# A change to a kernel

A Trainium2 kernel in raw Bass. Each change is traced through the code before it is run; then its result is given, and at the end why.

## The inputs

From the reference program:

~~~python
D_MODEL = 1024
BATCH = 1
SEQ = 512
DEPTH = 1
N_HEADS = 16
HEAD_DIM = 64
N_KV = 4
GROUP = N_HEADS // N_KV
ROPE_DIM = HEAD_DIM // 4
ROPE_THETA = 500000.0
CMP_BLOCK = 32
CMP_STRIDE = 16
CMP_HIDDEN = 4 * HEAD_DIM
SEL_BLOCK = 64
SEL_TOPK = 16
WINDOW = 512
Q_BLOCK = 128
CONV_DIM = D_MODEL
CONV_WIDTH = 31
D_FF = ((8 * D_MODEL // 3 + 255) // 256) * 256
EPS = 1e-6
SPLIT_SIZES = [N_HEADS * HEAD_DIM] + [N_KV * HEAD_DIM] * 6 + [3 * N_HEADS, CONV_DIM, CONV_DIM, D_MODEL, D_MODEL]
IN_COLS = sum(SPLIT_SIZES)
_first_inputs = first_inputs
_narrow_inputs = first_inputs
POOL_WINDOWS = (2, 4, 8, 16)
N_POOL_GROUPS = 4
POOL_WIDTH = D_MODEL // 2
POOL_GROUP = POOL_WIDTH // N_POOL_GROUPS
POOL_OUT_GROUP = D_MODEL // N_POOL_GROUPS
DN_HEADS = 8
DN_HEAD_DIM = 128
DN_WIDTH = DN_HEADS * DN_HEAD_DIM
CONV_K = 4
CHUNK = 64
D_FF_2 = 4 * D_MODEL
PLE_DIM = 256
LN_EPS = 1e-5
RMS_EPS = 1e-6
L2_EPS = 1e-6
DEEPNORM_ALPHA = (2.0 * DEPTH) ** 0.25
QKV_WIDTH = 3 * DN_WIDTH
def setup_inputs(seed=0):
    out = dict(first_inputs(seed))
    for name, value in second_inputs(seed + 1).items():
        if name != "x":
            out[name + "_2"] = value
    for name, value in third_inputs(seed + 2).items():
        if name != "x":
            out[name + "_3"] = value
    return out
def setup_inputs(seed=0):
    import zlib
    import numpy as np
    out = dict(_drawn_inputs(seed))
    spreads = {}
    factors = {'g_mix_3': 2.69, 'g_pe_3': 19.821, 'sinks_3': 4.763, 'rel_bias_3': 4.497}
    for name, (base, spread) in spreads.items():
        noise = np.random.default_rng([zlib.crc32(name.encode()), seed]).standard_normal(out[name].shape)
        drawn = base * np.exp(spread * noise) if base else spread * noise
        out[name] = __import__('jax').numpy.asarray(drawn.astype(out[name].dtype))
    for name, factor in factors.items():
        out[name] = (out[name] * factor).astype(out[name].dtype)
    return out
~~~

## The kernel

This version passes the check below. Parts that the changes do not touch are left out, as marked.

~~~python
import math
from contextlib import ExitStack
import numpy as np
import concourse.bass as bass
from concourse import mybir
F32 = mybir.dt.float32
F32R = mybir.dt.float32r
I32 = mybir.dt.int32
ALU = mybir.AluOpType
ACT = mybir.ActivationFunctionType
AX = mybir.AxisListType
P = 128
S = 512
D = 1024
KT = D // P
TT = S // P
NH, DH, NKV = 16, 64, 4
# ... lines 18 to 21 left out
NCMP = 31
DFF1 = 2816
NSLICE1 = DFF1 // P
NEG = -1.0e30
# ... lines 26 to 35 left out
    first, count, n = {}, {}, 0
# ... lines 37 to 42 left out
    at, n = {}, 0
    for name, k in named:
        at[name] = n
        n += k
    return at, n
COLS = {
# ... lines 49 to 54 left out
CONSTS = {
# ... lines 56 to 68 left out
        at = CONSTS[block][0][name]
# ... lines 70 to 85 left out
    first = (m % 2 == 1) & (k == m - 1)
# ... lines 87 to 99 left out
def build(nc, t, out, blocks=(1, 2, 3)):
    ctx = ExitStack()
    FIRST, COUNT, LAST, n_units = plan(blocks)
    with ctx:
        def sb(name, shape, dt=F32):
            return ctx.enter_context(nc.sbuf_tensor(name, shape, dt))
        def sem(name):
            return ctx.enter_context(nc.semaphore(name))
        psum = ctx.enter_context(nc.psum_tensor("bank", [P, 8 * 512], F32))
        bank = [psum[:, 512 * i:512 * i + 512] for i in range(8)]
        raw = sb("raw", [P, 2, 1024])
        w_hi = sb("w_hi", [P, 2, KT, P], F32R)
        w_lo = sb("w_lo", [P, 2, KT, P], F32R)
        X = sb("X", [P, KT, S])
        with nc.sbuf_tensor("act_f", [P, 4 * KT * S], F32) as act_f:
# ... lines 115 to 117 left out
        MASKS = 2 * P + TT * NCMP
        with nc.sbuf_tensor("mask_r", [P, MASKS], F32R) as mask_r:
# ... lines 120 to 123 left out
        tmp = sb("tmp", [P, 4, S])
        stat = sb("stat", [P, 2, S])
        HI, LO = (act[:, 0, 0], act[:, 1, 0]), (act[:, 0, 1], act[:, 1, 1])
        A, B = 0, 1
        def col(block, name, i=0, n=1):
            return cols[:, bass.ds(COLS[block][0][name] + i, n)]
        def const(block, name, n=1, i=0):
            at = CONSTS[block][0][name] + i
            return cst[:, at:at + n]
        ident, ones = const(1, "ident", 128), const(1, "ones", 128)
        IDENT_R, CAUSAL_R, CMP_MASK_R = mask_r[:, 0:P], mask_r[:, P:2 * P], mask_r[:, 2 * P:MASKS]
# ... lines 135 to 140 left out
        at = [MASKS]
        def region(n):
            a = at[0]
            at[0] += n
            assert at[0] <= BIG, at[0]
            return big[:, a:a + n]
# ... lines 147 to 150 left out
        V_TOK = region(5 * TT * P).rearrange("p (u t f) -> p u t f", u=5, t=TT)
# ... lines 152 to 160 left out
        O_TOK = region(2 * S).rearrange("p (b q n) -> p b q n", b=2, q=TT)
# ... lines 162 to 164 left out
        CMP_FACTOR = region(8).rearrange("p (b q) -> p b q", b=2)
        MX = region(16).rearrange("p (b k) -> p b k", b=2)
        SUMS = region(8).rearrange("p (b k) -> p b k", b=4)
        FACTOR = region(2)
        HID = stat.rearrange("p a t -> p (a t)")[:, 0:4 * 124].rearrange("p (m c n) -> p m c n", m=2, c=2)
        at[0] = 0
# ... lines 171 to 179 left out
        WIN = region(2 * (S + 16)).rearrange("p (c t) -> p c t", t=S + 16)
        BA = region(TT * 16).rearrange("p (q c) -> p q c", q=TT)
        at[0] = after_heads
# ... lines 183 to 185 left out
        UM, ATT, KG = ([tile4(), tile4()] for _ in range(3))
        VNEW, RHS, ST = region(P), region(P), region(P)
        XM, EG = stat[:, 0].rearrange("p (q n) -> p q n", q=TT), stat[:, 1]
        VB = tmp[:, 2:4].rearrange("p b (q n) -> p b q n", q=TT)
        spare = act_f[:, 2 * KT * S:].rearrange("p (b c t) -> p b c t", b=2, t=S)[:, :, 4:8]
# ... lines 191 to 211 stand in the diff
        w_loaded = [sem("w_loaded_even"), sem("w_loaded_odd")]
        w_hi_ready, w_lo_ready = sem("w_hi_ready"), sem("w_lo_ready")
        mm_done = sem("mm_done")
        act_read, dve_read = sem("act_read"), sem("dve_read")
        sq_ready, sq_summed, mean_ready = sem("sq_ready"), sem("sq_summed"), sem("mean_ready")
        sq_added, x_summed = sem("sq_added"), sem("x_summed")
        var_ready, rstd_ready, centered = sem("var_ready"), sem("rstd_ready"), sem("centered")
        full_made, hi_made, lo_made = sem("full_made"), sem("hi_made"), sem("lo_made")
# ... lines 220 to 223 left out
        blocks_made, hidden_sum, hidden_ready, cmp_sum, cmp_ready = (
            sem("blocks_made"), sem("hidden_sum"), sem("hidden_ready"), sem("cmp_sum"), sem("cmp_ready"))
        qk_done, neg_ready, exp_done, tr_done, pt_act, pv_done, merged = (
            sem(n) for n in ("qk_done", "neg_ready", "exp_done", "tr_done", "pt_act", "pv_done", "merged"))
        pads_zero, keys_zero, combined, o_turned = (sem(n) for n in ("pads_zero", "keys_zero", "combined", "o_turned"))
# ... lines 229 to 238 stand in the diff
        rope_sin, o_read, normed = sem("rope_sin"), sem("o_read"), sem("normed")
        masks_made = sem("masks_made")
        tok_tr, tok_kept = sem("tok_tr"), sem("tok_kept")
        chunk_ready = sem("chunk_ready")
# ... lines 243 to 260 left out
            def add(self, k, n=1):
                self[k] = self[k] + n
                return self[k]
        block = ctx.enter_context(nc.Block())
        @block.sync
        def _(sp):
# ... lines 267 to 274 left out
        def _(pool):
            if 1 in blocks:
                pool.memset(Z[:, :, 0:TAPS - 1], 0.0).then_inc(pad_cleared, 1)
            def low_half(U, u):
                pool.wait_ge(w_hi_ready, U + 1)
                pool.tensor_tensor(w_lo[:, u], raw[:, u].rearrange("p (k n) -> p k n", k=KT),
                                   w_hi[:, u].bitcast(F32), ALU.subtract).then_inc(w_lo_ready, 1)
            def low_halves(a, b):
                with pool.Fori(a // 2, b // 2) as i:
                    for u in range(2):
                        low_half(2 * i + u, u)
            def decay_arguments(h):
                rows = RB[:, h % 2].rearrange("p x (q n) -> p x q n", q=TT)
# ... lines 288 to 304 left out
            else:
                heads, end = FIRST["pool_w"], FIRST["pool_w"] + 18
# ... lines 307 to 310 left out
                low_half(heads + 1, 1)
                decay_arguments(1)
                for h in range(1, 9):
                    low_half(heads + 2 * h, 0)
# ... lines 315 to 321 stand in the diff
            def link(ins):
                ins.then_inc(act_step, 1)
                a.wait_ge(act_step, c.add("step"))
# ... lines 325 to 334 left out
            def split_hi(U, u):
                a.wait_ge(w_loaded[u], (U - u) * 8 + 16)
                a.wait_ge(mm_done, U - 1)
                a.copy(w_hi[:, u].rearrange("p k n -> p (k n)"), raw[:, u]).then_inc(w_hi_ready, 1)
# ... lines 339 to 361 left out
            def loop(name, epilogue=None):
                first, n = FIRST[name], COUNT[name]
                def two(i):
                    for u in range(2):
                        s = (first + u) % 2
                        split_hi(first + 2 * i + u + 1, 1 - s)
                        if epilogue:
                            epilogue(i, u, first + 2 * i + u, s)
                if first == 0:
                    two(0)
                with a.Fori(1 if first == 0 else 0, n // 2) as i:
                    two(i)
# ... lines 374 to 385 left out
            def token_major(name, n, dst, func=lambda k: ACT.Copy, between=lambda k: None):
                base = c["tok"]
                for k in range(n + 1):
                    if k < n:
                        U = FIRST[name] + k
                        split_hi(U + 1, (U + 1) % 2)
                        between(k)
                        a.wait_ge(mm_done, U + 1)
                        if k >= 2:
                            a.wait_ge(tok_tr, base + k - 1)
# ... lines 396 to 403 stand in the diff
                base, used = c["read"], c["dve_read"]
                def epilogue(i, u, U, s):
                    if u == 0:
                        a.wait_ge(mm_done, U + 1)
                        a.wait_ge(dve_read, used + i)
# ... lines 409 to 437 left out
            def block_1():
# ... lines 439 to 453 left out
                def pairs_of_positions():
                    a.wait_ge(roped, 2)
                    for m in range(2):
                        for g in range(NKV):
                            src = QK[(g % 2) * DH:(g % 2) * DH + DH, 12 + 2 * m + g // 2, :]
                            a.dma_start(X[0:DH, 4 * m + g, :], src).then_inc(pair_keys_in, 16)
                            a.dma_start(X[DH:P, 4 * m + g, 0:S - 1], src[:, 1:S]).then_inc(pair_keys_in, 16)
                def keys_in_halves():
                    for branch, chunk in ((0, 8), (1, 10)):
                        for parity in range(2):
                            for odd in range(2):
# ... lines 465 to 471 stand in the diff
                    U = FIRST["compress"] + k
                    split_hi(U + 1, (U + 1) % 2)
                    if k % 2:
                        m, mt = k // 4, k // 2 % 2
                        a.wait_ge(mm_done, U + 1)
# ... lines 477 to 482 left out
                for half in range(2):
                    rows = slice(half * DH, half * DH + DH)
# ... lines 485 to 497 left out
                def silus(first, end, base):
                    tables(SILU)
                    for k in range(first, end):
# ... lines 501 to 503 left out
                        a.activation(tmp[:, k % 2], Z_OUT[:, k], ACT.Silu, bias=col(1, "conv_nb", k),
                                     scale=col(1, "conv_ng", k)).then_inc(full_made, 1)
# ... lines 506 to 582 left out
            def block_2():
                load_cols(2)
                layer_norm()
                def keep(dst):
                    def epilogue(i, u, U, s):
                        a.wait_ge(mm_done, U + 1)
# ... lines 589 to 595 stand in the diff
                tables(LOG_EXP)
                a.wait_ge(sp_in, 2)
                link(a.activation(SPA, SPS, ACT.Abs))
                link(a.activation(SPU, SPA, ACT.Exp, scale=-1.0))
                link(a.activation(EXA[:, 0], col(2, "a_log", 0, 8), ACT.Exp))
# ... lines 601 to 612 left out
                for k in range(24):
# ... lines 614 to 619 left out
                    if k == 22:
                        tables(LOG_EXP)
                        a.wait_ge(l2_sum, 16)
                        a.activation(HT[:, 5:7].rearrange("p x q h -> p (x q h)"), bank[5][:, 0:64], ACT.Ln,
                                     bias=const(2, "eps")).then_inc(lr_done, 1)
# ... lines 625 to 735 left out
                def keep_gate_a(i, u, U, s):
                    gb = GATE_B2[:, bass.ds(2 * i + u, 1), :].rearrange("p a t -> p (a t)")
# ... lines 738 to 756 left out
            def block_3():
# ... lines 758 to 762 left out
                a.dma_start(HOT[0:33], t["bucket"]).then_inc(rel_in, 16)
                rstd()
                a.wait_ge(bias_sum, 1)
                a.copy(BROW[0:8], bank[5][0:8, 0:384]).then_inc(bias_kept, 1)
                a.wait_ge(bias_kept, 1)
# ... lines 768 to 797 stand in the diff
                    w = S - P * (3 - m % 4)
# ... lines 799 to 847 stand in the diff
                    loop(f"up_{q}_3")
                    if q < 3:
                        loop(f"down_{q}_3")
# ... lines 851 to 867 left out
        def _(v):
            c = Count()
            def link(ins):
                ins.then_inc(dve_step, 1)
                v.wait_ge(dve_step, c.add("step"))
# ... lines 873 to 1178 left out
            def to_operand(src, dst, k):
                v.tensor_copy(HI[dst][:, k], src).then_inc(hi_made, 1)
                v.wait_ge(hi_made, c.add("made"))
                v.tensor_tensor(LO[dst][:, k], src, HI[dst][:, k].bitcast(F32), ALU.subtract).then_inc(lo_made, 1)
# ... lines 1183 to 1407 left out
            def embed(b):
# ... lines 1409 to 1416 left out
                first, reads, used, added = FIRST[f"ple_{b}"], c["act_read"], c["dve_read"], c["added"]
                for k in range(KT):
# ... lines 1419 to 1426 left out
                    else:
                        v.wait_ge(x_added, added + k + 1)
                        add_chunk(X, k)
                if b == 3:
                    add_square(KT - 1)
                c.add("act_read", 8)
                c.add("dve_read", 8)
# ... lines 1434 to 1520 stand in the diff
                residual_add_norm("w_o_3")
                rms_norm("g_mlp", A, 3)
                for q in range(4):
                    squared_relu(f"up_{q}_3", B)
# ... lines 1525 to 1534 left out
        def _(pe):
            c = Count()
            def three(o, l_hi, l_lo, r_hi, r_lo, start, stop):
                pe.matmul(o, l_hi, r_hi, start=start, stop=False)
                pe.matmul(o, l_hi, r_lo, start=False, stop=False)
                return pe.matmul(o, l_lo, r_hi, start=False, stop=stop)
# ... lines 1541 to 1546 left out
            def unit(U, s, dst, nk=KT, made=None):
                pe.wait_ge(w_lo_ready, U + 1)
                for k in range(nk):
                    if made is not None:
                        pe.wait_ge(lo_made, made + k + 1)
                    ins = three(bank[s][:], w_hi[:, s, k], w_lo[:, s, k], HI[dst][:, k], LO[dst][:, k], k == 0, k == nk - 1)
                ins.then_inc(mm_done, 1)
# ... lines 1554 to 1556 left out
            def single(name, reader, dst, nk=KT, fresh=False):
                first, key = FIRST[name], "act_read" if reader is act_read else "dve_read"
                base = c[key]
                banks_free()
                with pe.Fori(0, COUNT[name] // 2) as i:
                    for u in range(2):
                        pe.wait_ge(reader, base + 2 * i + (u - 1 if base + u else 0))
                        unit(first + 2 * i + u, (first + u) % 2, dst, nk, c["made"] if fresh and u == 0 else None)
                c.add(key, COUNT[name])
                if fresh:
                    c.add("made", nk)
# ... lines 1568 to 1669 left out
                def gate_filler(i):
                    U, k = FA + 2 + i // KT, i % KT
                    if k == 0:
                        pe.wait_ge(w_lo_ready, U + 1)
                        pe.wait_ge(act_read, c["act_read"] + 2 + i // KT)
                    ins = three(bank[1], w_hi[:, U % 2, k], w_lo[:, U % 2, k], HI[A][:, k], LO[A][:, k], k == 0, k == KT - 1)
                    if k == KT - 1:
                        ins.then_inc(mm_done, 1)
# ... lines 1678 to 1757 left out
            def made(n):
                pe.wait_ge(lo_made, c.add("made", n))
# ... lines 1760 to 1959 left out
            def block_3():
# ... lines 1961 to 1968 left out
                for k in range(4):
                    pe.matmul(bank[2 + k][:], const(3, "turn", 128), BIAS_T[:, 2 * k:2 * k + 2], start=True, stop=True)\
                      .then_inc(bias_turned, 1)
                banks_free()
                U = FIRST["kb_3"]
                unit(U, U % 2, A)
# ... lines 1975 to 2063 stand in the diff
                    for u in range(2):
                        U, s = first + 2 * i + u, (first + u) % 2
                        pe.wait_ge(dve_read, base + 2 * i + (u - 1 if base + u else 0))
                        pe.wait_ge(w_lo_ready, U + 1)
# ... lines 2068 to 2102 left out
    q, kc, vc, ks, vs, kw, vw, ng, ua, ub, ga, gc = [units(w[:, a:b]) for a, b in zip(edges[:-1], edges[1:])]
# ... lines 2104 to 2114 left out
    pool, qkv, gz, ba, ga, gb = [units(w[:, a:b]) for a, b in zip(edges[:-1], edges[1:])]
# ... lines 2116 to 2124 left out
    qa, ka, va, qb, kb, vb, ga, gb = [units(w[:, a:b]) for a, b in zip(edges[:-1], edges[1:])]
# ... lines 2126 to 2134 left out
        at = COLS[block][0][name] + i
# ... lines 2136 to 2188 left out
~~~

## The check

Each version is built for the chip and then run in the instruction-level simulator with its race detector on. The run must end, and the outputs must be finite and agree with the reference within bounds. A version can fail by a data race, a semaphore race, a deadlock, NaN or inf, wrong values, a read of memory that it has not written, or a refusal by the build. The simulator fills memory that was never written with NaN and refuses most reads of bytes that still belong to an earlier tile.

## Change 1, to the kernel above

~~~diff
--- before.py
+++ after.py
@@ -191,21 +191,27 @@
         RB, QG = spare[:, :, 0:3], spare[:, :, 3]
         ROWS = RB[:, 1]
         head_rows = nc.dram_tensor("head_rows", (8, 3, S), F32, kind="Internal").ap() if 2 in blocks else None
-        at[0] = 0
-        QKB = region(13 * S).rearrange("p (c t) -> p c t", t=S)
-        KBD = region(2 * S).rearrange("p (g t) -> p g t", t=S)
-        V3 = region(5 * TT * P).rearrange("p (u t f) -> p u t f", u=5, t=TT)
-        GATE_B = QKB[:, 0:KT]
+        at[0] = MASKS
+        QA, QB = (region(4 * S).rearrange("p (c t) -> p c t", t=S) for _ in range(2))
+        VP = region(8 * TT * P).rearrange("p (h t f) -> p h t f", h=8, t=TT)
+        VW = region(4 * TT * P).rearrange("p (x t f) -> p x t f", x=4, t=TT)
         BIAS = region(8 * 256).rearrange("p (h n) -> p h n", h=8)
         LS = region(8 * S).rearrange("p (b a t) -> p b a t", b=2, a=TT)
         BIAS_T = LS[:, 1].rearrange("p a t -> p (a t)").rearrange("p (h n) -> p h n", h=8)
-        GATE_A = LS.rearrange("p b a t -> p (b a) t")
-        SC = region(TT * 256).rearrange("p (n k) -> p n k", n=TT)
-        P3 = SC.rearrange("p n k -> p (n k)").rearrange("p (a t) -> p a t", a=2)
-        PB = region(TT * 256).rearrange("p (n k) -> p n k", n=TT)
-        PTB = region(TT * 256).rearrange("p (n k) -> p n k", n=TT)
-        SW = region(24).rearrange("p (x n) -> p x n", x=6)
-        REL, HOT, BROW = SC[:, 0, 0:8], PB.rearrange("p n k -> p (n k)")[:, 0:384], PTB.rearrange("p n k -> p (n k)")[:, 0:384]
+        SC = region(2 * S).rearrange("p (b n k) -> p b n k", b=2, n=2)
+        P3 = SC.rearrange("p b n k -> p b (n k)")
+        PTB = region(S).rearrange("p (n k) -> p n k", n=2)
+        SW = region(16).rearrange("p (x b n) -> p x b n", x=4, b=2)
+        FREE = [region(S) for _ in range(6)]
+        GATE_TILES = FREE + [QA[:, 0], QB[:, 0], VP[:, 0].rearrange("p t f -> p (t f)"), VP[:, 1].rearrange("p t f -> p (t f)"),
+                             QA[:, 1], QB[:, 1], VP[:, 2].rearrange("p t f -> p (t f)"), VP[:, 3].rearrange("p t f -> p (t f)"),
+                             QA[:, 2], QB[:, 2]]
+        REL, HOT, BROW = SC[:, 0, 0, 0:8], FREE[4][:, 0:384], FREE[5][:, 0:384]
+        KEYS3 = act_f[:, 2 * KT * S:].rearrange("p (b c t) -> p b c t", b=2, t=S)
+        def sb_keys(h):
+            return KEYS3[:, h % 2, h // 2]
+        def sw_keys(g, parity):
+            return KEYS3[:, parity, 5 + 2 * g]
         bias_rows = nc.dram_tensor("bias_rows", (8, 384), F32, kind="Internal").ap() if 3 in blocks else None
         params_in, consts_in = sem("params_in"), sem("consts_in")
         x_in = sem("x_in")
@@ -229,10 +235,11 @@
         c_scores, c_shifted, c_exp, c_kept = (sem(n) for n in ("c_scores", "c_shifted", "c_exp", "c_kept"))
         z_ready, sp_ready, l_ready, suffixed, a_ready, pv3_done, y_kept = (
             sem(n) for n in ("z_ready", "sp_ready", "l_ready", "suffixed", "a_ready", "pv3_done", "y_kept"))
-        sw_qk, sw_kept, sw_neg, sw_exp, sw_scaled, sw_tr, sw_pt_act, sw_pt_dve, sw_pv = (
-            sem(n) for n in ("sw_qk", "sw_kept", "sw_neg", "sw_exp", "sw_scaled", "sw_tr", "sw_pt_act", "sw_pt_dve", "sw_pv"))
-        rel_in, rel_fill, bias_sum, bias_kept, bias_out, bias_in, kb_in, q_scaled, bias_turned, bias_placed = (
-            sem(n) for n in ("rel_in", "rel_fill", "bias_sum", "bias_kept", "bias_out", "bias_in", "kb_in", "q_scaled",
+        sw_qk, sw_kept, sw_neg, sw_exp, sw_scaled, sw_tr, sw_pt, sw_pv, masks_made_3, later_added, pads_zero_3, gates_open = (
+            sem(n) for n in ("sw_qk", "sw_kept", "sw_neg", "sw_exp", "sw_scaled", "sw_tr", "sw_pt", "sw_pv", "masks_made_3",
+                             "later_added", "pads_zero_3", "gates_open"))
+        rel_in, rel_fill, bias_sum, bias_kept, bias_out, bias_in, kb_in, bias_turned, bias_placed = (
+            sem(n) for n in ("rel_in", "rel_fill", "bias_sum", "bias_kept", "bias_out", "bias_in", "kb_in",
                              "bias_turned", "bias_placed"))
         pooled_mm, z_gate, gated_2, relu_made, p_in, x_added = (
             sem(n) for n in ("pooled_mm", "z_gate", "gated_2", "relu_made", "p_in", "x_added"))
@@ -315,7 +322,20 @@
                     if h + 1 < 8:
                         decay_arguments(h + 1)
                     low_half(heads + 2 * h + 1, 1)
-                low_halves(end, n_units)
+                early, late = FIRST["down_0_2"] // 2 * 2, FIRST["qk_3"] // 2 * 2
+                low_halves(end, early)
+                pool.wait_ge(mm_done, FIRST["up_0_2"])
+                for n, zeros in enumerate((VP[:, 0::2, :, DH:P], VP[:, 1::2, :, 0:DH], VW[:, 0::2, :, DH:P], VW[:, 1::2, :, 0:DH])):
+                    low_half(early + n, n % 2)
+                    pool.memset(zeros, 0.0).then_inc(pads_zero_3, 1)
+                low_halves(early + 4, late)
+                pool.wait_ge(mm_done, FIRST["ple_2"] + 6)
+                pool.wait_ge(w_lo_ready, late)
+                for n, (rows, parity, tiles) in enumerate(((slice(DH, P), 0, slice(0, 4)), (slice(DH, P), 0, slice(5, 8, 2)),
+                                                           (slice(0, DH), 1, slice(0, 4)), (slice(0, DH), 1, slice(5, 8, 2)))):
+                    pool.memset(KEYS3[rows, parity, tiles], 0.0).then_inc(pads_zero_3, 1)
+                    pool.wait_ge(pads_zero_3, 5 + n)
+                low_halves(late, n_units)
         @block.scalar
         def _(a):
             c = Count()
@@ -396,8 +416,9 @@
                         a.activation(stat[:, k % 2], bank[U % 2][:], func(k)).then_inc(act_read, 1)
                     if k >= 1:
                         a.wait_ge(tok_tr, base + k)
-                        to, n_cols = dst(k - 1)
-                        a.copy(to, bank[6 + (k - 1) % 2].rearrange("p (q n) -> p q n", q=TT)[:, :, 0:n_cols]).then_inc(tok_kept, 1)
+                        for to, which in dst(k - 1):
+                            ins = a.copy(to, bank[6 + (k - 1) % 2].rearrange("p (q n) -> p q n", q=TT)[:, :, which])
+                        ins.then_inc(tok_kept, 1)
                 c.add("read", n)
                 c.add("tok", n)
             def gate(func):
@@ -465,7 +486,7 @@
                                 to = act[parity * DH:parity * DH + DH, 1, branch, 4 * parity + odd:4 * parity + 4:2].bitcast(F32)
                                 a.dma_start(to, QK[odd * DH:odd * DH + DH, chunk:chunk + 2, :]).then_inc(keys_in, 16)
                 tables(SIGMOID)
-                token_major("token_major", 5, lambda k: (V_TOK[:, k], P),
+                token_major("token_major", 5, lambda k: [(V_TOK[:, k], slice(0, P))],
                             lambda k: ACT.Sigmoid if k == 4 else ACT.Copy, lambda k: pairs_of_positions() if k == 0 else None)
                 tables(SILU)
                 for k in range(8):
@@ -589,7 +610,7 @@
                         a.copy(dst[:, bass.ds(2 * i + u, 1), :].rearrange("p a t -> p (a t)"), bank[s][:]).then_inc(act_read, 1)
                     return epilogue
                 loop("pool_in", keep(U_POOL[:, :, 16:]))
-                token_major("beta_a", 1, lambda k: (BA, 16))
+                token_major("beta_a", 1, lambda k: [(BA, slice(0, 16))])
                 a.wait_ge(tok_kept, c["tok"])
                 tables(SIGMOID)
                 a.activation(BETA, BA[:, :, 0:8], ACT.Sigmoid).then_inc(beta_made, 1)
@@ -768,30 +789,43 @@
                 a.dma_start(bias_rows, BROW[0:8]).then_inc(bias_out, 16)
                 a.wait_ge(bias_out, 16)
                 a.dma_start(BIAS_T, bass.AP(tensor=bias_rows.tensor, offset=0, ap=[[1, P], [384, 8], [1, 256]])).then_inc(bias_in, 16)
-                def keep(i, u, U, s):
+                for k in range(12):
+                    U = FIRST["qk_3"] + k
+                    split_hi(U + 1, (U + 1) % 2)
                     a.wait_ge(mm_done, U + 1)
-                    a.copy(QKB[:, bass.ds(2 * i + u, 1), :].rearrange("p a t -> p (a t)"), bank[s][:]).then_inc(act_read, 1)
-                loop("qk_3", keep)
+                    if 4 <= k < 8:
+                        for h in range(2):
+                            rows = slice(h * DH, h * DH + DH)
+                            ins = a.copy(sb_keys(2 * (k - 4) + h)[rows], bank[U % 2][rows])
+                        ins.then_inc(act_read, 1)
+                    else:
+                        a.activation(QA[:, k] if k < 4 else QB[:, k - 8], bank[U % 2][:], ACT.Copy, scale=0.125).then_inc(act_read, 1)
                 for k in range(4):
                     a.wait_ge(bias_turned, k + 1)
                     a.copy(BIAS[:, 2 * k:2 * k + 2].rearrange("p h n -> p (h n)"), bank[2 + k][:]).then_inc(bias_placed, 1)
                 U = FIRST["kb_3"]
                 split_hi(U + 1, (U + 1) % 2)
                 a.wait_ge(mm_done, U + 1)
-                a.copy(QKB[:, 12], bank[U % 2][:]).then_inc(act_read, 1)
+                for g in range(2):
+                    rows = slice(g * DH, g * DH + DH)
+                    ins = a.copy(sw_keys(g, g)[rows], bank[U % 2][rows])
+                ins.then_inc(act_read, 1)
                 c.add("read", 13)
                 a.wait_ge(act_read, c["read"])
                 for g in range(2):
-                    for h in range(2):
-                        a.dma_start(KBD[h * DH:h * DH + DH, g, :], QKB[g * DH:g * DH + DH, 12, :]).then_inc(kb_in, 16)
-                token_major("v_3", 5, lambda k: (V3[:, k], P))
+                    here, other = slice(g * DH, g * DH + DH), slice((1 - g) * DH, (1 - g) * DH + DH)
+                    a.dma_start(sw_keys(g, 1 - g)[other], sw_keys(g, g)[here]).then_inc(kb_in, 16)
+                halves = (slice(0, DH), slice(DH, P))
+                token_major("v_3", 5, lambda k: [(VP[:, 2 * k + h, :, halves[h]], halves[h]) for h in range(2)] if k < 4 else
+                            [(VW[:, 2 * g + h, :, halves[h]], halves[g]) for g in range(2) for h in range(2)])
+                FG = FIRST["gate_a_3"]
                 def softplus_tail(m):
                     w = S - P * (3 - m % 4)
                     a.wait_ge(z_ready, m + 1)
                     if m >= 2:
                         a.wait_ge(l_ready, m - 1)
                     e = stat[:, m % 2, 0:w]
-                    link(a.activation(e, bank[2 + m % 4][:, 0:w], ACT.Abs))
+                    link(a.activation(e, bank[2 + m % 3][:, 0:w], ACT.Abs))
                     link(a.activation(e, e, ACT.Exp, scale=-1.0))
                     a.activation(e, e, ACT.Ln, bias=1.0).then_inc(sp_ready, 1)
                 def weights(m):
@@ -799,49 +833,47 @@
                     a.wait_ge(suffixed, m + 1)
                     if m >= 4:
                         a.wait_ge(pv3_done, m - 3)
-                    a.activation(tmp[:, m % 4, 0:w], bank[2 + m % 4][:, 0:w], ACT.Exp).then_inc(a_ready, 1)
+                    a.activation(tmp[:, m % 4, 0:w], bank[2 + m % 3][:, 0:w], ACT.Exp).then_inc(a_ready, 1)
+                def window_exps(w):
+                    a.wait_ge(sw_neg, w + 1)
+                    a.activation(SW[:, 3, w % 2], SW[:, 1, w % 2], ACT.Exp, bias=col(3, "sinks", w // 2))
+                    for j in range(2):
+                        s = SC[:, w % 2, j, P if w % 2 == j == 0 else 0:]
+                        ins = a.activation(s, s, ACT.Exp, bias=SW[:, 1, w % 2, j:j + 1], accum_out=SW[:, 2, w % 2, j:j + 1])
+                    ins.then_inc(sw_exp, 1)
+                def window_pt(w):
+                    a.wait_ge(sw_tr, w + 1)
+                    if w:
+                        a.wait_ge(sw_pv, w)
+                    lo = P if w % 2 == 0 else 0
+                    a.copy(PTB.rearrange("p n k -> p (n k)")[:, lo:], bank[7][:, lo:]).then_inc(sw_pt, 1)
+                def keep_gate(u):
+                    a.wait_ge(mm_done, FG + u + 1)
+                    a.copy(GATE_TILES[u], bank[1][:]).then_inc(act_read, 1)
                 tables(LOG_EXP)
-                for m in range(33):
-                    if m < 32:
-                        softplus_tail(m)
-                    if m >= 1:
-                        weights(m - 1)
-                def window_exps(h):
-                    a.wait_ge(sw_neg, h + 1)
-                    if h:
-                        a.wait_ge(sw_tr, h)
-                        a.wait_ge(sw_scaled, h)
-                    a.activation(SW[:, 4], SW[:, 2], ACT.Exp)
-                    for n in range(TT):
-                        lo = P if n == 0 else 0
-                        ins = a.activation(PB[:, n, lo:], SC[:, n, lo:], ACT.Exp, bias=SW[:, 1, n:n + 1], accum_out=SW[:, 3, n:n + 1])
-                    ins.then_inc(sw_exp, 1)
-                def window_pt(h):
-                    a.wait_ge(sw_tr, h + 1)
-                    if h:
-                        a.wait_ge(sw_pv, h)
-                    a.copy(PTB.rearrange("p n k -> p (n k)")[:, P:512], bank[4][:, P:512]).then_inc(sw_pt_act, 1)
-                for h in range(9):
-                    if h < 8:
-                        U = FIRST["gate_a_3"] + h
-                        split_hi(U + 1, (U + 1) % 2)
-                        window_exps(h)
-                        a.wait_ge(mm_done, U + 1)
-                        a.copy(GATE_A[:, h], bank[U % 2][:]).then_inc(act_read, 1)
-                    if h >= 1:
-                        window_pt(h - 1)
-                def keep_gates(i, u, U, s):
-                    ga, gb = (x[:, bass.ds(2 * i + u, 1), :].rearrange("p a t -> p (a t)") for x in (GATE_A, GATE_B))
-                    a.activation(ga, ga, ACT.Sigmoid)
-                    a.wait_ge(mm_done, U + 1)
-                    a.activation(gb, bank[s][:], ACT.Sigmoid).then_inc(act_read, 1)
-                a.wait_ge(sw_pv, 8)
+                for i in range(34):
+                    if i % 2 == 0:
+                        if 2 <= i:
+                            keep_gate(i // 2 - 1)
+                        if i < 32:
+                            split_hi(FG + i // 2 + 1, (FG + i // 2 + 1) % 2)
+                    if i < 32:
+                        softplus_tail(i)
+                    if i % 2 and i < 32:
+                        window_exps(i // 2)
+                    if 1 <= i <= 32:
+                        weights(i - 1)
+                    if i % 2 == 0 and i >= 2:
+                        window_pt(i // 2 - 1)
+                c.add("read", 16)
+                a.wait_ge(sw_pv, 16)
                 a.dma_start(P3, t["p3"]).then_inc(p_in, 16)
                 tables(SIGMOID)
-                a.wait_ge(act_read, c["read"] + 8)
-                loop("gate_b_3", keep_gates)
-                c.add("read", 16)
-                loop("up_3")
+                a.wait_ge(act_read, c["read"])
+                for n in range(8):
+                    a.activation(GATE_TILES[n], GATE_TILES[n], ACT.Sigmoid)
+                    a.activation(GATE_TILES[8 + n], GATE_TILES[8 + n], ACT.Sigmoid).then_inc(gates_open, 1)
+                    split_hi(FIRST["up_3"] + n + 1, (FIRST["up_3"] + n + 1) % 2)
                 c.add("dve_read", 8)
                 stage_with_norm("w_o_3")
                 for q in range(4):
@@ -1434,87 +1466,85 @@
                 c.add("added", 8)
             def block_3():
                 next_block(3)
-                v.memset(SC[:, 0, :], NEG).then_inc(rel_fill, 1)
+                v.memset(SC[:, 0, 0], NEG).then_inc(rel_fill, 1)
                 rms_norm("g_mix", A, 3, squares=True)
                 v.wait_ge(bias_sum, 1)
-                v.memset(SC[:, 0, 0:P], NEG).then_inc(rel_fill, 1)
-                reads = c["act_read"]
-                v.wait_ge(act_read, reads + 12)
-                v.tensor_scalar(QKB[:, 0:4], QKB[:, 0:4], 0.125, None, ALU.mult).then_inc(q_scaled, 1)
-                v.tensor_scalar(QKB[:, 8:12], QKB[:, 8:12], 0.125, None, ALU.mult).then_inc(q_scaled, 1)
+                v.memset(SC[:, 0, 0, 0:P], NEG).then_inc(rel_fill, 1)
+                v.tensor_copy(IDENT_R, ident).then_inc(masks_made_3, 1)
+                v.tensor_copy(CAUSAL_R, const(3, "mask_t", P)).then_inc(masks_made_3, 1)
                 c.add("act_read", 18)
                 def softplus(m):
                     h, st = m // 4, 3 - m % 4
                     w = S - P * st
                     v.wait_ge(sp_ready, m + 1)
                     v.wait_ge(suffixed, max(4 * (h - 1), 0))
-                    link(v.scalar_tensor_tensor(LS[:, h % 2, st, 0:w], bank[2 + m % 4][:, 0:w], 0.0, stat[:, m % 2, 0:w],
-                                                ALU.max, ALU.add))
-                    v.tensor_tensor(LS[:, h % 2, st, 0:P], LS[:, h % 2, st, 0:P], const(3, "strict", 128), ALU.mult)\
-                     .then_inc(l_ready, 1)
+                    v.scalar_tensor_tensor(LS[:, h % 2, st, 0:w], bank[2 + m % 3][:, 0:w], 0.0, stat[:, m % 2, 0:w],
+                                           ALU.max, ALU.add).then_inc(l_ready, 1)
+                def add_later(m):
+                    h, st = m // 4, 3 - m % 4
+                    w = S - P * st
+                    mine = LS[:, h % 2, st, P:w]
+                    v.wait_ge(suffixed, m + 1)
+                    v.tensor_tensor(mine, mine, LS[:, h % 2, st + 1, 0:w - P], ALU.add).then_inc(later_added, 1)
+                    v.wait_ge(later_added, 2 * h + m % 4)
+                def window_scores(w):
+                    h, b = w // 2, w % 2
+                    v.wait_ge(sw_qk, w + 1)
+                    if w >= 2:
+                        v.wait_ge(sw_tr, w - 1)
+                    if b == 0:
+                        v.tensor_tensor(SC[:, 0, 0, P:], bank[6][:, P:256], BIAS[:, h, P:], ALU.add)
+                        ins = v.tensor_tensor(SC[:, 0, 1], bank[6][:, 256:512], BIAS[:, h], ALU.add)
+                    else:
+                        ins = v.tensor_tensor(SC[:, 1], bank[6].rearrange("p (n k) -> p n k", n=2),
+                                              BIAS[:, h:h + 1].to_broadcast([P, 2, 256]), ALU.add)
+                    ins.then_inc(sw_kept, 1)
+                    v.wait_ge(sw_kept, w + 1)
+                    link(v.tensor_reduce(SW[:, 0, b], SC[:, b], AX.X, ALU.max))
+                    v.tensor_scalar(SW[:, 1, b], SW[:, 0, b], col(3, "sinks", h), -1.0, ALU.max, ALU.mult).then_inc(sw_neg, 1)
+                def window_scale(w):
+                    b = w % 2
+                    v.wait_ge(sw_exp, w + 1)
+                    link(v.tensor_tensor(SW[:, 2, b], SW[:, 2, b], SW[:, 3, b], ALU.add))
+                    link(v.reciprocal(SW[:, 2, b], SW[:, 2, b]))
+                    for j in range(2):
+                        s = SC[:, b, j, P if b == j == 0 else 0:]
+                        ins = v.tensor_scalar(s, s, SW[:, 2, b, j:j + 1], None, ALU.mult)
+                    ins.then_inc(sw_scaled, 1)
                 v.wait_ge(mm_done, FIRST["qk_3"])
                 v.wait_ge(bias_turned, 4)
-                for m in range(32 + 3):
-                    if m < 32:
-                        softplus(m)
-                    if m >= 10 and (m - 10) % 8 == 0:
-                        p = (m - 10) // 8
-                        v.wait_ge(pv3_done, 8 * p + 8)
-                        to_operand(bank[6 + p % 2][:], B, p)
-                def window_scores(h):
-                    v.wait_ge(sw_qk, h + 1)
-                    v.wait_ge(sw_exp, h)
-                    v.tensor_tensor(SC[:, 0, P:], bank[2][:, P:256], BIAS[:, h, P:], ALU.add)
-                    v.tensor_tensor(SC[:, 1], bank[2][:, 256:512], BIAS[:, h], ALU.add)
-                    link(v.tensor_tensor(SC[:, 2:4], bank[3].rearrange("p (n k) -> p n k", n=2),
-                                         BIAS[:, h:h + 1].to_broadcast([P, 2, 256]), ALU.add))
-                    link(v.tensor_reduce(SW[:, 0], SC, AX.X, ALU.max))
-                    link(v.tensor_scalar(SW[:, 0], SW[:, 0], col(3, "sinks", h), None, ALU.max))
-                    link(v.tensor_scalar(SW[:, 1], SW[:, 0], -1.0, None, ALU.mult))
-                    v.tensor_scalar(SW[:, 2], SW[:, 1], col(3, "sinks", h), None, ALU.add).then_inc(sw_neg, 1)
-                def window_scale(h):
-                    v.wait_ge(sw_exp, h + 1)
-                    link(v.tensor_tensor(SW[:, 5], SW[:, 3], SW[:, 4], ALU.add))
-                    link(v.reciprocal(SW[:, 5], SW[:, 5]))
-                    for n in range(TT):
-                        lo = P if n == 0 else 0
-                        ins = v.tensor_scalar(PB[:, n, lo:], PB[:, n, lo:], SW[:, 5, n:n + 1], None, ALU.mult)
-                    ins.then_inc(sw_scaled, 1)
-                def window_pt(h):
-                    v.wait_ge(sw_tr, h + 1)
-                    v.wait_ge(sw_pv, h)
-                    v.tensor_copy(PTB.rearrange("p n k -> p (n k)")[:, 512:], bank[5][:]).then_inc(sw_pt_dve, 1)
                 v.wait_ge(bias_placed, 4)
                 v.wait_ge(rel_fill, 2)
-                for h in range(9):
-                    if h < 8:
-                        window_scores(h)
-                    if h >= 1:
-                        window_pt(h - 1)
-                    if h < 8:
-                        window_scale(h)
-                    if h and h % 2 == 0:
-                        v.wait_ge(sw_pv, h)
-                        to_operand(bank[6 + (h - 1) // 2 % 2][:], B, 4 + (h - 1) // 2)
+                for i in range(35):
+                    if i >= 10 and (i - 10) % 8 == 0:
+                        p = (i - 10) // 8
+                        v.wait_ge(pv3_done, 8 * p + 8)
+                        to_operand(bank[5][:], B, p)
+                        v.wait_ge(sw_pv, 4 * p + 4)
+                        to_operand(bank[0][:], B, 4 + p)
+                    if i < 32:
+                        softplus(i)
+                        if i % 2:
+                            window_scale(i // 2)
+                        else:
+                            window_scores(i // 2)
+                    if 1 <= i <= 32 and (i - 1) % 4 in (1, 2):
+                        add_later(i - 1)
                 v.wait_ge(act_read, c.add("act_read", 16))
                 first, made, full, used = FIRST["up_3"], c["made"], c["full"], c["dve_read"]
-                with v.Fori(0, 4) as i:
-                    for u in range(2):
-                        n, s = 2 * i + u, (first + u) % 2
-                        ga = GATE_A[:, bass.ds(n, 1), :].rearrange("p a t -> p (a t)")
-                        gb = GATE_B[:, bass.ds(n, 1), :].rearrange("p a t -> p (a t)")
-                        hi = HI[A][:, bass.ds(n, 1), :].rearrange("p a t -> p (a t)")
-                        lo = LO[A][:, bass.ds(n, 1), :].rearrange("p a t -> p (a t)")
-                        v.wait_ge(mm_done, first + n + 1)
-                        v.wait_ge(lo_made, made + n - 1)
-                        v.tensor_tensor(tmp[:, u], bank[s][:], ga, ALU.mult)
-                        v.tensor_tensor(tmp[:, 2 + u], bank[2 + s][:], gb, ALU.mult).then_inc(dve_read, 1)
-                        v.wait_ge(dve_read, used + n + 1)
-                        v.tensor_tensor(tmp[:, u], tmp[:, u], tmp[:, 2 + u], ALU.add).then_inc(full_made, 1)
-                        v.wait_ge(full_made, full + n + 1)
-                        v.tensor_copy(hi, tmp[:, u]).then_inc(hi_made, 1)
-                        v.wait_ge(hi_made, made + n + 1)
-                        v.tensor_tensor(lo, tmp[:, u], hi.bitcast(F32), ALU.subtract).then_inc(lo_made, 1)
+                for n in range(8):
+                    s = (first + n) % 2
+                    v.wait_ge(gates_open, n + 1)
+                    v.wait_ge(mm_done, first + n + 1)
+                    v.wait_ge(lo_made, made + n - 1)
+                    v.tensor_tensor(tmp[:, n % 2], bank[s][:], GATE_TILES[n], ALU.mult)
+                    v.tensor_tensor(tmp[:, 2 + n % 2], bank[2 + s][:], GATE_TILES[8 + n], ALU.mult).then_inc(dve_read, 1)
+                    v.wait_ge(dve_read, used + n + 1)
+                    v.tensor_tensor(tmp[:, n % 2], tmp[:, n % 2], tmp[:, 2 + n % 2], ALU.add).then_inc(full_made, 1)
+                    v.wait_ge(full_made, full + n + 1)
+                    v.tensor_copy(HI[A][:, n], tmp[:, n % 2]).then_inc(hi_made, 1)
+                    v.wait_ge(hi_made, made + n + 1)
+                    v.tensor_tensor(LO[A][:, n], tmp[:, n % 2], HI[A][:, n].bitcast(F32), ALU.subtract).then_inc(lo_made, 1)
                 c.add("made", 8)
                 c.add("full", 8)
                 c.add("dve_read", 8)
@@ -1975,89 +2005,92 @@
                 c.add("act_read", 1)
                 banks_free()
                 token_major("v_3", 5)
+                FG = FIRST["gate_a_3"]
                 def scores(m):
                     h, st = m // 4, 3 - m % 4
-                    half, ch = slice((h % 2) * DH, (h % 2) * DH + DH), h // 2
-                    if m >= 4:
-                        pe.wait_ge(a_ready, m - 3)
-                    pe.matmul(bank[2 + m % 4][:, 0:S - P * st], QKB[half, 4 + ch, st * P:st * P + P], QKB[half, ch, st * P:],
-                              start=True, stop=False, skip_group_check=True).then_inc(z_ready, 1)
+                    o = bank[2 + m % 3][:, 0:S - P * st]
+                    if m >= 3:
+                        pe.wait_ge(a_ready, m - 2)
+                    pe.matmul(o, sb_keys(h)[:, st * P:st * P + P], QA[:, h // 2, st * P:],
+                              start=True, stop=False, skip_group_check=True)
+                    pe.matmul(o[:, 0:P], IDENT_R, CAUSAL_R, start=False, stop=False, skip_group_check=True).then_inc(z_ready, 1)
                 def suffix(m):
                     h, st = m // 4, 3 - m % 4
-                    o, w = bank[2 + m % 4], S - P * st
+                    o, w = bank[2 + m % 3], S - P * st
                     pe.wait_ge(l_ready, m + 1)
-                    pe.matmul(o[:, 0:P], ident, const(3, "mask_t", 128), start=False, stop=False, skip_group_check=True)
                     ins = pe.matmul(o[:, 0:w], const(3, "minus_sum", 128), LS[:, h % 2, st, 0:w], start=False, stop=st == 3,
                                     skip_group_check=True)
-                    for later in range(st + 1, TT):
-                        ins = pe.matmul(o[:, (later - st) * P:w], const(3, "minus_ones", 128), LS[:, h % 2, later, 0:S - P * later],
-                                        start=False, stop=later == TT - 1, skip_group_check=True)
+                    if st < 3:
+                        if st < 2:
+                            pe.wait_ge(later_added, 2 * h + 2 - st)
+                        ins = pe.matmul(o[:, P:w], const(3, "minus_ones", 128), LS[:, h % 2, st + 1, 0:w - P],
+                                        start=False, stop=True, skip_group_check=True)
                     ins.then_inc(suffixed, 1)
                 def values(m):
                     h, st = m // 4, 3 - m % 4
-                    if m % 8 == 0:
-                        pe.wait_ge(lo_made, c["made"] + max(h // 2 - 1, 0))
+                    if m % 8 == 0 and m:
+                        pe.wait_ge(lo_made, c["made"] + m // 4 - 1)
                     pe.wait_ge(a_ready, m + 1)
-                    o = bank[6 + h // 2 % 2][(h % 2) * DH:(h % 2) * DH + DH, st * P:]
-                    pe.matmul(o, V3[:, h // 2, st, (h % 2) * DH:(h % 2) * DH + DH], tmp[:, m % 4, 0:S - P * st],
-                              start=st == 3, stop=st == 0, skip_group_check=True).then_inc(pv3_done, 1)
+                    pe.matmul(bank[5][:, st * P:], VP[:, h, st], tmp[:, m % 4, 0:S - P * st], start=m % 8 == 0, stop=m % 8 == 7,
+                              skip_group_check=True).then_inc(pv3_done, 1)
+                def window_scores(w):
+                    h = w // 2
+                    pe.wait_ge(sw_kept, w)
+                    for j in range(2):
+                        n = 2 * (w % 2) + j
+                        lo = P if n == 0 else 0
+                        ins = pe.matmul(bank[6][:, j * 256 + lo:j * 256 + 256], QB[:, h // 2, n * P:n * P + P],
+                                        sw_keys(h // 4, h % 2)[:, (n - 1) * P + lo:(n + 1) * P], start=True, stop=True)
+                    ins.then_inc(sw_qk, 1)
+                def window_transposes(w):
+                    pe.wait_ge(sw_scaled, w + 1)
+                    pe.wait_ge(sw_pt, w)
+                    for j in range(2):
+                        for e in range(1 if w % 2 == j == 0 else 0, 2):
+                            ins = pe.transpose(bank[7][:, j * 256 + e * P:j * 256 + e * P + P], SC[:, w % 2, j, e * P:e * P + P], ident)
+                    ins.then_inc(sw_tr, 1)
+                def window_values(w):
+                    h = w // 2
+                    pe.wait_ge(sw_pt, w + 1)
+                    if w % 4 == 0 and w:
+                        pe.wait_ge(lo_made, c["made"] + w // 2)
+                    for j in range(2):
+                        n = 2 * (w % 2) + j
+                        for e in range(1 if n == 0 else 0, 2):
+                            ins = pe.matmul(bank[0][:, n * P:n * P + P], VW[:, 2 * (h // 4) + h % 2, n - 1 + e], PTB[:, j, e * P:e * P + P],
+                                            start=h % 2 == n == 0, stop=h % 2 == 1 and n == 3 and e == 1, skip_group_check=True)
+                    ins.then_inc(sw_pv, 1)
+                def gate_filler(i):
+                    U = FG + i // 2
+                    if i % 2 == 0:
+                        pe.wait_ge(w_lo_ready, U + 1)
+                        pe.wait_ge(act_read, c["act_read"] + i // 2)
+                    for k in range(4 * (i % 2), 4 * (i % 2) + 4):
+                        ins = three(bank[1], w_hi[:, U % 2, k], w_lo[:, U % 2, k], HI[A][:, k], LO[A][:, k], k == 0, k == KT - 1)
+                    if i % 2:
+                        ins.then_inc(mm_done, 1)
                 banks_free()
                 pe.wait_ge(tok_kept, c["tok"])
-                pe.wait_ge(q_scaled, 2)
                 pe.wait_ge(bias_placed, 4)
-                for m in range(34):
-                    if m < 32:
-                        scores(m)
-                    if 1 <= m <= 32:
-                        suffix(m - 1)
-                    if m >= 2:
-                        values(m - 2)
-                made(4)
-                def window_scores(h):
-                    half, g = slice((h % 2) * DH, (h % 2) * DH + DH), h // 4
-                    pe.wait_ge(sw_neg, h)
-                    for n in range(TT):
-                        lo = P if n == 0 else 0
-                        ins = pe.matmul(bank[2 + n // 2][:, (n % 2) * 256 + lo:(n % 2) * 256 + 256],
-                                        QKB[half, 8 + h // 2, n * P:n * P + P], KBD[half, g, (n - 1) * P + lo:(n + 1) * P],
-                                        start=True, stop=True)
-                    ins.then_inc(sw_qk, 1)
-                def window_transposes(h):
-                    pe.wait_ge(sw_scaled, h + 1)
-                    pe.wait_ge(sw_pt_act, h)
-                    pe.wait_ge(sw_pt_dve, h)
-                    for n in range(TT):
-                        for j in range(1 if n == 0 else 0, 2):
-                            at = (n % 2) * 256 + j * P
-                            ins = pe.transpose(bank[4 + n // 2][:, at:at + P], PB[:, n, j * P:j * P + P], ident)
-                    ins.then_inc(sw_tr, 1)
-                def window_values(h):
-                    pe.wait_ge(sw_pt_act, h + 1)
-                    pe.wait_ge(sw_pt_dve, h + 1)
-                    if h % 2 == 0 and h >= 4:
-                        pe.wait_ge(lo_made, c["made"] + h // 2 - 1)
-                    half = slice((h % 2) * DH, (h % 2) * DH + DH)
-                    for n in range(TT):
-                        o = bank[6 + h // 2 % 2][half, n * P:n * P + P]
-                        for j in range(1 if n == 0 else 0, 2):
-                            ins = pe.matmul(o, V3[:, 4, n - 1 + j, (h // 4) * DH:(h // 4) * DH + DH], PTB[:, n, j * P:j * P + P],
-                                            start=j == (1 if n == 0 else 0), stop=j == 1)
-                    ins.then_inc(sw_pv, 1)
-                pe.wait_ge(kb_in, 64)
-                pe.wait_ge(a_ready, 32)
-                for h in range(9):
-                    if h < 8:
-                        window_scores(h)
-                        U = FIRST["gate_a_3"] + h
-                        if h:
-                            pe.wait_ge(act_read, c["act_read"] + h - 1)
-                        unit(U, U % 2, A)
-                    if h >= 1:
-                        window_transposes(h - 1)
-                        window_values(h - 1)
-                c.add("act_read", 8)
-                single("gate_b_3", act_read, A)
-                made(4)
+                pe.wait_ge(masks_made_3, 2)
+                pe.wait_ge(pads_zero_3, 8)
+                pe.wait_ge(kb_in, 32)
+                for i in range(34):
+                    if i < 32:
+                        scores(i)
+                        if i % 2 == 0:
+                            window_scores(i // 2)
+                        gate_filler(i)
+                    if 1 <= i <= 32:
+                        suffix(i - 1)
+                    if i % 2 == 0 and i >= 2:
+                        window_transposes(i // 2 - 1)
+                    if i >= 2:
+                        values(i - 2)
+                    if i % 2 and i >= 3:
+                        window_values((i - 3) // 2)
+                c.add("act_read", 16)
+                made(8)
                 first, base = FIRST["up_3"], c["dve_read"]
                 banks_free()
                 with pe.Fori(0, 4) as i:
~~~

### Trace

1. Hunks in order.
 - Layout: block 3 regions now start at `MASKS`. New names are `QA`, `QB`, `VP`, `VW`, a double-buffered `SC`, a smaller `PTB`, `FREE`, `GATE_TILES`, and `KEYS3` over the B half of `act_f`.
 - Semaphores: `sw_pt`, `masks_made_3`, `later_added`, `pads_zero_3` and `gates_open` are added; `q_scaled`, `sw_pt_act` and `sw_pt_dve` go.
 - Pool: `low_halves` is cut at `early` and `late`, with eight memsets.
 - Scalar: `token_major` takes lists; both attentions and 16 gate units share one loop.
 - Vector: one loop of 35 trips, with `add_later`.
 - Tensor: one loop of 34 trips on banks 0 to 7.

2. Space. 380 + 4096 + 4096 + 2048 + 2048 + 4096 + 1024 + 512 + 16 + 3072 = 21388 words, against 19480 before. `BIG` is set in lines left out, so no total can be compared.

3. Pool. Does it block its own feeder? `pool.wait_ge(mm_done, FIRST["up_0_2"])` needs low halves only below `up_0_2`, and `low_halves(end, early)` has made them. The second wait, `FIRST["ple_2"] + 6`, needs units up to `ple_2`+5. The number of ple units and their operand are in lines left out. The printed lines show no cycle.

4. Zero halves. `sb_keys(h)` is `KEYS3[:, h % 2, h // 2]`. An even head is written on rows 0:64 and an odd one on rows 64:128. The memsets clear rows 64:128 of parity 0 and rows 0:64 of parity 1, for tiles 0..3, 5 and 7. `sw_keys(g, g)` is copied by Scalar and `sw_keys(g, 1-g)[other]` comes by DMA: two DMAs give 32, matching `pe.wait_ge(kb_in, 32)`. `VP` and `VW` pads are complementary in the same way. PE waits for `pads_zero_3` at 8, and eight increments exist. Every contracted row has a writer.

5. Does `to_operand(..., B, p)` overwrite live keys? At i = 10 (p = 0), chunk 0 holds heads 0 and 1, and `pv3_done` 8 covers them. Chunk 4 holds no key. At p = 1, chunk 5 is `sw_keys(0)`, last read at w = 7, and `sw_pv` 8 has been awaited. At p = 3, chunk 7 falls after `sw_pv` 16. Chunk 6 is free. This closes.

6. Mask moved before softplus. Masked z is about -1e30: `Abs` gives 1e30, `Exp` with scale -1 gives 0, `Ln` gives 0, and max(z, 0) + 0 = 0. This matches the dropped `strict` multiply if both constants mask the same pairs; their definitions are left out. Everything stays finite. `IDENT_R` and `CAUSAL_R` are rewritten in block 3, with `masks_made_3` awaited at 2.

7. Suffix sums. At m%4 = 1 (st = 2), PE reads LS[3]. Then `add_later` adds LS[3] to LS[2][P:] after `suffixed` m+1. At st = 1 PE awaits `later_added` 2h+1, at st = 0 2h+2; Vector's waits are 2h+1 and 2h+2. For head 7 they end at 16, and two increments per head over eight heads give 16. Slot reuse: `suffixed` >= 4(h-1) covers head h-2.

8. Score banks. `2 + m % 3` is reused after `a_ready` m-2, which is the exp of m-3. For m = 3, `a_ready` 1 suffices. `stat[:, m % 2]` is protected by `l_ready` m-1, and `tmp[:, m % 4]` by `pv3_done` m-3. Banks 2 to 5 held bias turns; `bias_placed` 4 frees them.

9. Accumulation in banks 5 and 0. The Trainium skill's PSUM page says a start clears the bits of the whole bank in the written quadrants, and later writes overwrite where bits are clear. Bank 5 starts at m%8 = 0 on columns 384:512. m = 1 overwrites 256:384 and adds on 384:512. The odd head then adds on rows that padding made zero. In bank 0, `h % 2 == n == 0` holds only for w%4 = 0, j = 0, e = 1, which is one matmul. Reuse: m = 8 awaits one `lo_made` and w = 4 awaits two, in Vector's order of bank 5 then bank 0. For m = 16 and w = 8 they are 3 and 4.

10. Window chain for w = 5 (i = 10).
 - PE awaits `sw_kept` 5. Vector awaits `sw_qk` 6 and `sw_tr` 4, so `SC[:,1]` is free after the transposes of w = 3.
 - Scalar exp is at i = 11, the scale at Vector i = 11, the transposes at PE i = 12, the copy at Scalar i = 12 and the values at PE i = 13.
 - `PTB` reuse awaits `sw_pv` 5. `SW[:,3]` = exp(sink + SW1) equals the earlier SW4.
 - For w even, columns 0:P of SC stay NEG, since exp and scaling start at P. The `chained == 0` test is true only for w even and j = 0.

11. Deadlock across engines. Vector i = 10 waits for `pv3_done` 8 (PE i = 9) and `sw_pv` 4 (PE i = 9, window 3). PE i = 9 needs `softplus(8)` and Scalar's `window_pt(3)` at i = 8, none of which needs Vector i = 10. `scores(i)` needs weights(i-3) at Scalar i-2. `suffix(i-1)` needs Vector i-1. At the end, i = 34 waits for `pv3_done` 32 and `sw_pv` 16, both at PE i = 33. No cycle.

12. Gate units. `gate_filler` at i = 2u awaits `act_read` base+u, supplied by `keep_gate(u-1)` at Scalar i = 2u, whose `mm_done` came at PE i = 2u-1. `split_hi(FG+u+1)` needs `mm_done` FG+u, just awaited. Overlays:
 - u = 6 writes `QA[:,0]` at i = 14, last read at m = 7.
 - u = 8 and 9 write `VP` 0 and 1 at i = 18 and 20, last read at PE i = 5 and 9.
 - u = 10 writes `QA[:,1]` at i = 22, last read at m = 15.
 - u = 13 writes `VP` 3 at i = 28, last read at PE i = 17.
 - u = 14 writes `QA[:,2]` at i = 30, last read at m = 23.
 - u = 15 writes `QB[:,2]` at i = 32, last read at w = 11.
 The awaited `mm_done` follows these reads, and the skill's TensorE page states that matmuls complete in program order.

13. Tail. `P3` over `SC` is loaded after `sw_pv` 16. `gates_open` n+1 precedes `split_hi(up_3+n+1)`, whose wait on `mm_done` up_3+n needs only earlier units. `made(8)` matches eight `to_operand` calls. Pool touches SBUF only, and no bank is shared unordered: 0 values, 1 gates, 2 to 4 scores, 5 values, 6 scores, 7 transposes.

14. Weighing. No printed line yields a fault. The riskiest new access is the placement of keys in the B operand while B is being filled, and `v.wait_ge(sw_pv, 4 * p + 4)` with `pv3_done` closes it. What remains is the unseen `BIG`, and what block 2's embedding reads while Pool clears pads. The forecast is a pass.

Verdict before the run: it passes the check (chance of passing: 72 in 100).

### Result

The version passed the check. It also gave the right result on a Trainium2 chip.

## Why change 1 passed

A near version failed with a data race:

~~~text
RaceCondition: Serialization hazard (Pool instruction with Q7 core 4 writing SBUF partitions 64-79 then Pool instruction with Q7 core 0 writing SBUF partitions 64-79): the earlier instruction is Pool instruction #424 and engine Pool is only synchronized with Pool instructions through #422 when the current instruction issues; two Q7 cores both reading, or both writing, the same 16 SBUF partitions at the same time can corrupt data and hang the Pool engine (seen on trn2 hardware). Make the Pool engine wait for the earlier instruction's completion before it issues the current one.
Earlier instruction:
[cut]
~~~

From that version to this one:

~~~diff
--- before.py
+++ after.py
@@ -331,7 +331,9 @@
                 low_halves(early + 4, late)
                 pool.wait_ge(mm_done, FIRST["ple_2"] + 6)
-                for tiles in (slice(0, 4), slice(5, 8, 2)):
-                    pool.memset(KEYS3[DH:P, 0, tiles], 0.0).then_inc(pads_zero_3, 1)
-                    pool.memset(KEYS3[0:DH, 1, tiles], 0.0).then_inc(pads_zero_3, 1)
+                pool.wait_ge(w_lo_ready, late)
+                for n, (rows, parity, tiles) in enumerate(((slice(DH, P), 0, slice(0, 4)), (slice(DH, P), 0, slice(5, 8, 2)),
+                                                           (slice(0, DH), 1, slice(0, 4)), (slice(0, DH), 1, slice(5, 8, 2)))):
+                    pool.memset(KEYS3[rows, parity, tiles], 0.0).then_inc(pads_zero_3, 1)
+                    pool.wait_ge(pads_zero_3, 5 + n)
                 low_halves(late, n_units)
         @block.scalar
~~~

The place most easily broken is the second group of Pool memsets. The rule comes from the message: two Pool instructions whose different Q7 cores write the same 16 partitions need a completion wait between them. Cores are counted from the operand's start partition. `low_half` writes `w_lo[:, u]` from partition 0, so core 4 has partitions 64-79. `KEYS3[DH:P, ...]` starts at 64, so core 0 has them. The bytes differ, but the 16 partitions are shared.

The near version went from `low_halves(early + 4, late)` to that memset with only `pool.wait_ge(mm_done, FIRST["ple_2"] + 6)`, and Pool was known complete only through #422 while #424 was outstanding. Likely #424 is the last `low_half` before the memset; the message does not name the pair in code. `pool.wait_ge(w_lo_ready, late)` now waits for all of those low halves.

The way back has the same hazard: `low_halves(late, n_units)` puts core 4 on partitions that core 0 just cleared. `pool.wait_ge(pads_zero_3, 5 + n)` waits out each memset: four earlier increments, then 5, 6, 7, 8. The near version had no wait there either; that second pair is not run, since the run stopped at the first. The `VP` and `VW` memsets start at partition 0, so they keep the cores of `low_half`.

The trace in hindsight. The forecast was right, but no step closed the main risk. Step 3 treated Pool's waits only as a possible deadlock and never mentioned `pool.wait_ge(w_lo_ready, late)`; step 4 checked who writes the zeros, not which Q7 core writes them. Step 14 named the wrong riskiest access.

Step 10 writes "The `chained == 0` test", which is not text of the code: the printed condition is the chained comparison `w % 2 == j == 0`, and what the step says of it, true only for w even and j = 0, holds. The counts recompute, among them 21388 and 19480 words, `later_added` 16 and the overlays at 14, 18, 22, 28, 30 and 32.

Steps 2, 3 and 6 leaned on left-out lines (`BIG`, the ple units, the mask constants). The pass settles that the space fits, that nothing deadlocks and that the values agree.

To carry over. When a Pool instruction whose operand starts at a partition other than 0 is placed among full-height Pool instructions, check for a completion wait both before and after it, even where the bytes do not overlap, because different Q7 cores then work on the same 16 partitions.
